# A change to a kernel

A Trainium2 kernel in raw Bass. Each change is traced through the code before it is run; then its result is given, and at the end why.

## The inputs

From the reference program:

~~~python
D_MODEL = 1024
BATCH = 1
SEQ = 512
DEPTH = 2
HEAD_DIM = 64
A_HEADS = 8
A_KV_HEADS = 2
A_GROUP = A_HEADS // A_KV_HEADS
A_WINDOW = 128
A_BLOCK = 128
A_BAND_BLOCKS = 3
B_HEADS = 8
GRID_W = 64
B_MAX_ROWS = 8
B_WIN_C = 16
B_QBLOCK_C = 16
B_KBAND_C = 32
FFN_HIDDEN = -(-8 * D_MODEL // (3 * 256)) * 256
ROPE_THETA = 10000.0
EPS = 1e-6
NEG = -1e30
A_Q_W = A_HEADS * HEAD_DIM
A_KV_W = A_KV_HEADS * HEAD_DIM
B_W = B_HEADS * HEAD_DIM
IN_WIDTHS = [A_Q_W, A_KV_W, A_KV_W, B_W, B_W, B_W, D_MODEL, D_MODEL]
IN_COLS = sum(IN_WIDTHS)
IN_SPLITS = np.cumsum(IN_WIDTHS)[:-1].tolist()
RET_HEADS = 4
RET_HEAD_DIM = 128
RET_WIDTH = RET_HEADS * RET_HEAD_DIM
RET_CHUNK = 128
ROPE_BASE = 10000.0
HGRN_HEADS = 4
HGRN_HEAD_DIM = 128
HGRN_WIDTH = HGRN_HEADS * HGRN_HEAD_DIM
HGRN_CHUNK = 32
CONV_WIDTH = 512
CONV_KERNEL = 31
N_BRANCH = 3
D_FF = 2816
FFN_CONV_KERNEL = 3
ALPHA = (2.0 * DEPTH) ** 0.25
BETA = (8.0 * DEPTH) ** -0.25
LN_EPS = 1e-5
D_IN = sum(IN_SEGMENTS)
def setup_inputs(seed=0):
    out = dict(first_inputs(seed))
    for name, value in second_inputs(seed + 1).items():
        if name != "x":
            out[name + "_2"] = value
    return out
def setup_inputs(seed=0):
    import zlib
    import numpy as np
    out = dict(_drawn_inputs(seed))
    spreads = {}
    factors = {'attn_norm_g': 2.806,
     'q_norm_a': 8.0,
     'k_norm_a': 8.0,
     'sink_a': 8.0,
     'q_norm_b': 6.513,
     'k_norm_b': 6.383,
     'conv_ln_g_2': 2.845,
     'conv_ln_b_2': 2.936}
    for name, (base, spread) in spreads.items():
        noise = np.random.default_rng([zlib.crc32(name.encode()), seed]).standard_normal(out[name].shape)
        drawn = base * np.exp(spread * noise) if base else spread * noise
        out[name] = __import__('jax').numpy.asarray(drawn.astype(out[name].dtype))
    for name, factor in factors.items():
        out[name] = (out[name] * factor).astype(out[name].dtype)
    return out
~~~

## The kernel

This version passes the check below. Parts that the changes do not touch are left out, as marked.

~~~python
import collections
import itertools
import numpy as np
import concourse.bass as bass
from concourse import mybir
P = 128
SEQ = 512
TT = SEQ // P
D = 1024
DC = D // P
DEPTH = 2
PANEL = 2048
RAW_SLOTS = 3
HI_SLOTS = 2
LINE = 256
EPS1 = 1e-6
EPS2 = 1e-5
NEG = -1e30
ALPHA = (2.0 * DEPTH) ** 0.25
FFN_CHUNKS = 22
FFN_PARTS = ((0, 8), (8, 8), (16, 6))
FFN_PANELS = FFN_CHUNKS + 4 * len(FFN_PARTS)
A_HEADS = 8
REL_ROW, REL_ROWS, REL_PAD = 31, 15, 16
CONV_K = 31
LEVELS = (1, 2, 4, 8, 16, 32, 64)
# ... lines 27 to 29 left out
ALU = mybir.AluOpType
ACT = mybir.ActivationFunctionType
# ... lines 32 to 34 left out
def offsets(widths):
    out, at = {}, 0
    for k, w in widths.items():
        out[k] = at
        at += w
    return out, at
# ... lines 41 to 43 left out
LEAD_PANELS, LEAD_SPLIT = 2, 5
X_PARTS = 4
Z_FIRST = ((0, 1), (4, 5), (2, 3))
class Steps:
    def __init__(self, sems, known):
        self.sems, self.known = sems, known
        self.count, self.found = {e: 0 for e in sems}, {}
    def mark(self, eng, *names):
        self.count[eng] += 1
        for name in names:
            assert name not in self.found, name
            self.found[name] = (eng, self.count[eng])
        return self.sems[eng], 1
    def after(self, *name):
        if self.known is None:
            return self.sems["pe"], 1
        eng, count = self.known[name]
        return self.sems[eng], count
class Ring:
    def __init__(self, n, first=0):
        self.n, self.first, self.i, self.owner, self.slot, self.prev = n, first, 0, {}, {}, {}
    def take(self, name):
        s = self.first + self.i % self.n
        self.i += 1
        assert name not in self.slot, name
        self.slot[name], self.prev[name] = s, self.owner.get(s)
        self.owner[s] = name
class Schedule:
    def __init__(self):
        self.items, self.loads, self.splits = [], [], 0
        self.wide, self.small, self.long = Ring(3, 0), Ring(4, 3), Ring(1, 7)
        self.tmp = {}
        self.last_use = {}
        self.planned = []
        self.panels = 0
    def add(self, *item):
        self.items.append(item)
    def load_ahead(self, n):
        while self.panels < min(n + RAW_SLOTS, len(self.planned)):
            src, words = self.planned[self.panels]
            self.loads.append(("w", src, words, self.panels))
            self.panels += 1
    def split_ahead(self, n):
        while self.splits < min(n + 1, len(self.planned)):
            self.round_next()
            self.rest_next()
    def round_next(self):
        self.add("round", self.splits, self.planned[self.splits][1])
    def rest_next(self):
        self.add("rest", self.splits, self.planned[self.splits][1])
        self.splits += 1
    def begin(self, n):
        self.load_ahead(n)
        self.split_ahead(n)
    def bias(self, l, h):
        self.loads.append(("bias", (l, h), 0, None))
    def ada_rows(self, l, j):
        if j == 0:
            self.loads.append(("cond", l, 0, None))
        self.loads.append(("ada", (l, j), 0, None))
# ... lines 104 to 125 left out
                def piece(i=i, cc=cc, job=job, k0=k0):
                    if i == 0 and k0 == 0:
                        self.begin(n)
                    if k0 == 0:
                        self.wide.take(job)
                    self.add("mm", n, width, [(k, cc, job) for k in range(k0, min(nk, k0 + size))], nk, rhs)
                    if i == 0 and k0 == 0:
                        self.split_ahead(n + 1)
                    if then and k0 + size >= nk:
                        then(job)
                yield piece
    def temp(self, ring, n, name):
        self.tmp.setdefault(ring, Ring(n)).take(name)
    def bank(self, job):
        return next(r.slot[job] for r in (self.wide, self.small, self.long) if job in r.slot)
    def before(self, name):
        return next(r.prev[name] for r in (self.wide, self.small, self.long, *self.tmp.values()) if name in r.slot)
def plan_panels(s, per_layer, narrow):
    for l in range(DEPTH):
        for i in range(per_layer):
            s.planned.append((l * per_layer + i, narrow.get(i, PANEL)))
PANELS1, PANELS2, ADA_PANELS = 63, 82, 24
NARROW_WORDS = FFN_PARTS[-1][1] * 256
PROJ_WORDS = 4 * 256
def rms_sum(s, l, w, c):
    if c > 0:
        s.temp("sq", 2, ("sq", l, w, c))
    s.add("ssq", l, w, c)
def rms_chunk(s, l, w, c):
    s.add("h", l, w, c)
    rms_sum(s, l, w, c)
def rms_root(s, l, w):
    s.small.take(("ss", l, w))
    s.add("rstd", l, w)
# ... lines 160 to 182 left out
        def evacuate(c):
            if c == 5 or c >= 14:
                s.temp("vf", 2, ("vf", l, c))
            else:
                s.temp("sq", 2, ("sq", l, c))
                s.temp("qn", 4, ("qn", l, c))
            s.add("evz", l, c)
        def head_sum(c):
            if c == 5 or c >= 14:
                s.small.take(("vt", l, c))
                s.add("vt", l, c)
                return
            s.small.take(("ss", l, c))
            s.temp("rs", 2, ("rs", l, c))
            s.add("ss", l, c)
            if c < 5:
                s.small.take(("rot", l, c))
                s.temp("t1", 2, ("t1", l, c))
                s.add("rot", l, c)
        def head_scale(c):
            if c < 5:
                s.temp("t2", 1, ("t2", l, c))
                s.add("rope", l, c)
            elif 5 < c < 14:
                s.add("scale", l, c)
        def finish(*cs):
            for c in cs:
                head_sum(c)
            for c in cs:
                head_scale(c)
# ... lines 213 to 226 left out
        def gap(pieces=1):
            for _ in range(pieces):
                if todo:
                    todo.pop(0)()
        def paced(slots):
            total, done = len(todo), 0
            for i in range(1, slots + 1):
                while done < -(-total * i // slots):
                    gap()
                    done += 1
                yield
            while True:
                yield
# ... lines 240 to 254 left out
            def then(job):
                evacuate(job[2])
                lag.append(job[2])
                if len(lag) > 1:
                    head_sum(lag[-2])
                if len(lag) > 2:
                    head_scale(lag[-3])
# ... lines 262 to 266 left out
        def bias_pair(g):
            for h in (2 * g, 2 * g + 1):
                s.temp("bm", 2, ("bm", l, h))
                s.add("bias", l, h)
            if g < 7:
                load_bias_pair(g + 1)
        def load_bias_pair(g):
            for h in (2 * g, 2 * g + 1):
                s.temp("bias", 2, ("bias", l, h))
                s.bias(l, h)
# ... lines 277 to 322 left out
    def gated(job):
        s.temp("sg", 2, ("sg", l, br, job[3]))
        s.add("evgate", l, br, job[3])
    def mixed(job):
        c = job[3]
        if br == 0:
            s.temp("ym", 8, ("ym", l, c))
        else:
            s.temp("mt", 2, ("mt", l, br, c))
        s.add("evmix", l, br, c)
# ... lines 333 to 341 left out
def mixer_panels():
    def head(q, k, v, g, i):
        return [("z", (q, i), (k, i)), ("z", (v, i), (g, i))]
    def conv(c):
        return [("z", ("ca", c), ("cb", c))]
    def mixed(br, cg, qs=(0, 1)):
        return [(kind, br, 4 * cg + 2 * q) for q in qs for kind in ("gate", "yp")]
    ret = [head("rq", "rk", "rv", "rg", i) for i in range(4)]
    hgrn = [head("gq", "gf", "gi", "gg", i) for i in range(4)]
    heads = conv(0) + ret[0] + ret[1] + conv(1) + ret[2] + ret[3]
    heads += hgrn[0] + conv(2) + hgrn[1] + hgrn[2] + conv(3) + hgrn[3]
    return heads, mixed(0, 0) + mixed(0, 1) + mixed(1, 0) + mixed(1, 1), mixed(2, 0) + mixed(2, 1)
# ... lines 354 to 366 left out
MIX_FROM = (0, 4, 8)
TAPS_FIRST = (0, 0, 0)
def out_stages(s, n, l, column, between=lambda: None, halfway=None):
    for p in range(4):
        def evict(c):
            s.add("evout", l, c)
            column(c)
        def middle():
            if p == 2:
                halfway()
            evict(2 * p)
# ... lines 378 to 412 left out
            def evict(c):
                s.add("evdown", l, part, c)
                if last and column:
                    column(c)
            def middle():
                if p == 2:
                    halfway()
                evict(2 * p)
# ... lines 421 to 473 left out
        def step():
            group = chain.pop(0) if chain else ()
            for item in group:
                run(item)
            return group
        def gap(free):
            for _ in range(taps_beside(step(), free)):
                if conv:
                    run(conv.pop(0))
        def finish(branch, h):
            while any(item[2:4] == (branch, h) and item[0] not in ("orec", "oend") for group in chain for item in group):
                step()
        def follow(*groups):
            if chain and chain[-1][0][0] == "orec":
                orec, oend = chain.pop()
                groups = groups[:1] + (groups[1] + (orec,), groups[2], groups[3] + (oend,)) + groups[4:]
            chain.extend(groups)
# ... lines 491 to 506 left out
                def item(kind, *more):
                    return (kind, l, b, i, *more)
# ... lines 509 to 518 left out
        def gated(job):
            s.temp("sg", 2, ("sg",) + job[1:])
            s.add("evgate", *job[1:])
        def mixed(job):
            _, _, br, c = job
            if br == 0:
                s.temp("ym", 8, ("ym", l, c))
            else:
                s.temp("mt", 2, ("mt", l, br, c))
            s.add("evmix", l, br, c)
# ... lines 529 to 559 left out
                    then(job)
            else:
                for j, piece in enumerate(s.lazy_product(n, nk, 256, cols, rhs, then)):
                    piece()
                    if l == 0 and i == 1 and j == 0:
                        s.add("setup")
                    if l == 0 and i == 2 and j == 0:
                        s.add("sines")
                    if i <= len(heads + gates):
                        gap(TAPS_FIRST[i] if l == 0 and i < len(TAPS_FIRST) else 3 if kind == "z" else 2)
            n += 1
        out_end, ffn_end = n + 4, n + 4 + FFN_PANELS
        n = out_stages(s, n, l, lambda c: ln_column(s, out_end, l, "mix", c), halfway=lambda: ln_half(s, l, "mix"))
        layer_norm_stages(s, l, "mix", (l, "ffn"))
        if l + 1 < DEPTH:
            s.add("tables", l + 1)
        n = ffn_stages(s, n, l, lambda c: ln_column(s, ffn_end, l, "ffn", c), halfway=lambda: ln_half(s, l, "ffn"))
        layer_norm_stages(s, l, "ffn", (l + 1, "mix") if l + 1 < DEPTH else None)
    return s
def closing_hooks(s, l, w, nk, p, middle):
    if p == 0:
        return {}
    if p < 3:
        return {nk: middle}
    def gathered():
        s.small.take(("mn", l, w))
        s.small.take(("ss", l, w))
        middle()
    def close_six():
        s.add("lngather", l, w)
        s.add("lnsix", l, w)
    return {nk: gathered, nk + nk // 2 + 1: close_six}
def ln_half(s, l, w):
    s.small.take(("mh", l, w))
    s.add("lnhalf", l, w)
SQUARED = (0, 1, 4, 2, 3, 5)
def ln_column(s, n, l, w, c):
    for i in {4: (0, 1), 5: (2, 3)}.get(c, ()):
        s.add("lnc", l, w, i)
    for i in {4: (0, 1, 4), 5: (2, 3, 5), 6: (6,), 7: (7,)}.get(c, ()):
        if i > 0:
            s.temp("lsq", 5, ("lsq", l, w, i))
        s.add("lnsq", l, w, i)
    if c == 5:
        s.add("lnshift", l, w, 6)
        s.add("lnshift", l, w, 7)
    if c == 6:
        s.split_ahead(n)
def layer_norm_stages(s, l, w, after):
    s.temp("rs", 2, ("rs", l, w))
    s.add("lnend", l, w)
    if after:
        s.round_next()
    for k in range(DC):
        if after:
            s.temp("hf", 2, ("hf", *after, k))
# ... lines 616 to 618 left out
    if after:
        s.add("lnlo", *after, DC - 1)
        s.rest_next()
def psum_banks(nc):
    return [nc.psum_tensor(f"bank{b}", [P, 512], F32) for b in range(8)]
class Map:
    def __init__(self, nc, tag, at, end):
        self.nc, self.tag, self.at, self.end = nc, tag, at, end
    def put(self, name, shape, dtype=F32, size=4):
        words = int(np.prod(shape[1:]))
        t = self.nc.alloc_sbuf_tensor_at(f"{name}_{self.tag}", shape, dtype, offset=self.at)
        self.at += (words * size + 31) // 32 * 32
        assert self.at <= self.end, (name, self.at, self.end)
        return t
    def line(self):
        self.at = -(-self.at // LINE) * LINE
    def region(self, nbytes):
        r = Map(self.nc, self.tag, self.at, self.at + nbytes)
        self.at += nbytes
        assert self.at <= self.end, (self.at, self.end)
        return r
    def again(self, start, end):
        return Map(self.nc, self.tag, start, end)
def perm_out(ap):
    return ap.rearrange("p (c r) -> p r c", r=8)
def token_tiles(t):
    if t == 0:
        return (1, 0), 384
    if t == TT - 1:
        return (3, 2), 0
    return (t - 1, t, t + 1), 128
STEPS = tuple((g, t) for g in range(8) for t in range(TT))
HALF = len(STEPS) // 2
def pair(i):
    g, t = STEPS[i]
    return (2 * g, 2 * g + 1), t
class Common:
    def __init__(self, nc, tag, s, steps, keep, mem, landed):
        self.nc, self.tag, self.s, self.steps, self.keep, self.landed = nc, tag, s, steps, keep, landed
        at = mem.at
        self.raw = [mem.put(f"raw{i}", [P, PANEL]) for i in range(RAW_SLOTS)]
        over = mem.again(at, mem.at)
        self.wlo = [over.put(f"wlo{i}", [P, PANEL], R32) for i in range(RAW_SLOTS)]
        self.whi = [mem.put(f"whi{i}", [P, PANEL], R32) for i in range(HI_SLOTS)]
        self.Hhi = mem.put("Hhi", [P, DC, SEQ], R32)
        self.Hlo = mem.put("Hlo", [P, DC, SEQ], R32)
    def reuse(self, eng, name):
        prev = self.s.before(name)
        if prev is not None:
            eng.wait_ge(*self.steps.after("free", prev))
# ... lines 669 to 685 left out
    def split_hi(self, act, n, words):
        act.wait_ge(self.landed[n % RAW_SLOTS], 16 * (n // RAW_SLOTS + 1))
        if n >= HI_SLOTS:
            act.wait_ge(*self.steps.after(*self.s.last_use[n - HI_SLOTS]))
        self.nc.scalar.activation(self.whi[n % HI_SLOTS][:, 0:words], self.raw[n % RAW_SLOTS][:, 0:words],
                                  ACT.Copy).then_inc(*self.steps.mark("act", ("whi", n)))
    def split_lo(self, dve, n, words):
        dve.wait_ge(*self.steps.after("whi", n))
        self.nc.vector.tensor_tensor(self.wlo[n % RAW_SLOTS][:, 0:words], self.raw[n % RAW_SLOTS][:, 0:words],
                                     self.whi[n % HI_SLOTS][:, 0:words].bitcast(F32),
                                     ALU.subtract).then_inc(*self.steps.mark("dve", ("wlo", n)))
    def products(self, pe, seen, n, width, pieces, nk, rhs):
        whi = self.whi[n % HI_SLOTS][:, 0:PANEL].rearrange("p (k n) -> p k n", n=width)
# ... lines 699 to 736 left out
    def out_of(self, job):
        return self.bank[self.s.bank(job)]
    def slot(self, ring, name):
        return self.s.tmp[ring].slot[name]
    def root(self, act, dve, job, rs, scale, eps):
        nc, steps = self.nc, self.steps
        tile = self.rs[self.slot("rs", rs)][:]
        if act is not None:
            self.reuse(act, rs)
            act.wait_ge(*steps.after(*job))
            nc.scalar.activation(tile, self.out_of(job)[:], ACT.Sqrt, bias=self.keep.eps[eps][:, 0:1],
                                 scale=scale).then_inc(*steps.mark("act", ("root",) + rs, ("free", job)))
        if dve is not None:
            dve.wait_ge(*steps.after("root", *rs))
            nc.vector.reciprocal(tile, tile).then_inc(*steps.mark("dve", ("recip",) + rs))
        return tile
def gate_stage(k, act, l, br, c):
    s, steps = k.s, k.steps
    job, sg = ("gate", l, br, c), ("sg", l, br, c)
    act.wait_ge(*steps.after(*job))
    k.reuse(act, sg)
    k.nc.scalar.activation(k.sg[k.slot("sg", sg)][:], k.out_of(job)[:], ACT.Sigmoid)\
        .then_inc(*steps.mark("act", sg, ("free", job)))
# ... lines 760 to 780 left out
def split_stage(k, eng, which, src, hi, lo, ready, name, frees):
    nc, steps = k.nc, k.steps
    if which == "act":
        eng.wait_ge(*steps.after(*ready))
        nc.scalar.activation(hi, src, ACT.Copy).then_inc(*steps.mark("act", ("hi",) + name))
    if which == "pool":
        eng.wait_ge(*steps.after("hi", *name))
        nc.gpsimd.tensor_tensor(lo, src, hi.bitcast(F32), ALU.subtract)\
            .then_inc(*steps.mark("pool", name, ("free", frees)))
def build_tables(nc, dve, act, steps, name, pos_i, inv, tmp, cos, sin, known_pos, parts=(0, 1)):
    TWO_PI = 2.0 * np.pi
# ... lines 792 to 794 left out
    MAGIC = 12582912.0
    ang, n, *rs = tmp
    if dve is not None:
# ... lines 798 to 803 left out
        for f in parts:
# ... lines 805 to 811 left out
            dve.wait_ge(*steps.after(name, f, 1))
            nc.vector.tensor_scalar(n, n, MAGIC, None, ALU.subtract).then_inc(*steps.mark("dve", (name, f, 2)))
            dve.wait_ge(*steps.after(name, f, 2))
            nc.vector.scalar_tensor_tensor(out=r, in0=n, scalar=-C1, in1=ang, op0=ALU.mult, op1=ALU.add)\
# ... lines 816 to 834 left out
    def __init__(self, nc, mem):
        mem.line()
        self.X = mem.put("X", [P, DC, SEQ])
        self.ident = mem.put("ident", [P, P])
        self.ones = mem.put("ones", [P, P])
        self.mod = mem.put("mod", [P, DEPTH, 48])
        self.eps = {EPS1: mem.put("eps1", [P, 1]), EPS2: mem.put("eps2", [P, 1])}
        mem.line()
def block_one(nc, io, known, banks, two):
    from contextlib import ExitStack
    s = schedule_one()
    with ExitStack() as ctx:
        def sem(name):
            return ctx.enter_context(nc.semaphore(name + "_1"))
# ... lines 849 to 859 left out
        k.bank = banks
# ... lines 861 to 871 left out
        QA, KD, VA = mem.put("QA", [P, 4, SEQ]), mem.put("KD", [P, 2, SEQ]), mem.put("VA", [P, TT, P])
# ... lines 873 to 876 left out
        QB, KB, VB = mem.put("QB", [P, 4, SEQ]), mem.put("KB", [P, 4, SEQ]), mem.put("VB", [P, TT, 4 * P])
# ... lines 878 to 884 left out
        k.rs = [qa, mem.put("rs", [P, SEQ])]
        def shared(name, start, count):
            m = mem.again(start, start + count * SEQ * 4)
            return [m.put(f"{name}{i}", [P, SEQ]) for i in range(count)]
# ... lines 889 to 903 left out
        after, mark, slot, reuse = steps.after, steps.mark, k.slot, k.reuse
        X = keep.X
# ... lines 906 to 910 left out
        def vcol(l, name, c=0):
            j = V1[name] + c
            return vec[:, l, j:j + 1]
        def ktile(t):
            return slice(t * P, (t + 1) * P)
        def invert(dve, l, c):
            r = k.rs[slot("rs", ("rs", l, c))][:]
            dve.wait_ge(*after("root", l, c))
            nc.vector.reciprocal(r, r).then_inc(*mark("dve", ("recip", l, c)))
            dve.wait_ge(*after("recip", l, c))
        def scores_of(l, h, t):
            return sc[slot("sc", ("sc", l, h, t))][:, 0:len(token_tiles(t)[0]) * P]
        block = ctx.enter_context(nc.Block())
        @block.sync
        def _(sp):
            def load_bias(l, h):
                reuse(sp, ("bias", l, h))
                base = REL_PAD + (l * 8 + h - A_HEADS) * REL_ROWS * REL_ROW + 7 * REL_ROW - 16
                for r in range(8):
                    src = bass.AP(tensor=d["rel"].tensor, offset=base - REL_ROW * r,
                                  ap=[[1, 16], [REL_ROW, 8], [1, 48]])
                    sp.dma_start(rel[h % 2][r:P:8], src).then_inc(bias_landed[h % 2], 16)
            sp.dma_start(vec[:], d["vec1"]).then_inc(gain_landed, 16)
            def load_x(i):
                cs = slice(i * DC // X_PARTS, (i + 1) * DC // X_PARTS)
                sp.dma_start(X[:, cs], d["x"][:, cs]).then_inc(x_landed[i], 16)
                if i == X_PARTS - 1:
                    for dst, src in ((keep.ones[:], d["ones"]), (keep.eps[EPS1][:], d["eps1"])):
                        sp.dma_start(dst, src).then_inc(const_landed, 16)
            def load_masks():
                sp.dma_start(maskA[:], d["maskA"]).then_inc(mask_landed, 16)
                sp.dma_start(maskB[:], d["maskB"]).then_inc(mask_landed, 16)
            def load_cond(l):
                sp.wait_ge(*after("m", l, DC - 1))
                sp.dma_start(cond[:], d["c"].partition_broadcast(P)).then_inc(cond_landed, 16)
            def load_ada(l, j):
                if j >= 2:
                    sp.wait_ge(*after("mod", l, 2 * (j - 2) + 1))
                if j == 1:
                    sp.wait_ge(*after("cond", l))
                sp.dma_start(ada[j % 2][:], d["wada"][l * ADA_PANELS + j]).then_inc(ada_landed[j % 2], 16)
# ... lines 952 to 997 left out
        def _(act):
# ... lines 999 to 1006 left out
            for kind, *a in s.items:
# ... lines 1008 to 1025 left out
                elif kind == "rstd":
# ... lines 1027 to 1032 left out
                    nc.scalar.activation(RX[:], k.out_of(("ss", l, w))[:], ACT.Sqrt, bias=keep.eps[EPS1][:, 0:1],
                                         scale=1.0 / D).then_inc(*mark("act", ("norm", l, w), ("free", ("ss", l, w))))
                elif kind == "h":
                    l, w, c = a
                    if l > 0 or w == "ffn":
                        act.wait_ge(*after("x", l, w, c))
                    elif c % (DC // X_PARTS) == 0:
                        act.wait_ge(x_landed[c * X_PARTS // DC], 16)
                    nc.scalar.activation(k.Hhi[:, c], X[:, c], ACT.Identity,
                                         scale=vcol(l, "attn_g" if w == "attn" else "ffn_g", c))\
# ... lines 1043 to 1089 left out
                elif kind == "evy":
# ... lines 1091 to 1094 left out
                    if c >= 4:
                        dst = k.Uhi[:, c].rearrange("p (r c) -> p c r", r=8)
                        src = y.rearrange("p (c r) -> p c r", r=8)
                    nc.scalar.activation(dst, src, ACT.Copy).then_inc(*mark("act", ("yhi", l, c)))
                elif kind == "evgate":
                    l, br, c = a
# ... lines 1101 to 1122 left out
        def _(dve):
            for kind, *a in s.items:
# ... lines 1125 to 1136 left out
                elif kind == "rstd":
# ... lines 1138 to 1142 left out
                    dve.wait_ge(*after("norm", l, w))
                    nc.vector.reciprocal(RX[:], RX[:]).then_inc(*mark("dve", ("rnorm", l, w)))
                elif kind == "h":
                    l, w, c = a
# ... lines 1147 to 1269 left out
                elif kind == "soft2":
# ... lines 1271 to 1274 left out
                    if i < HALF:
                        nc.vector.tensor_tensor(den[:, i % 2], den[:, i % 2], es[:, i % 2], ALU.add)\
                            .then_inc(*mark("dve", ("den", l, i)))
                        dve.wait_ge(*after("den", l, i))
                    nc.vector.reciprocal(rec[:, i % 2], den[:, i % 2]).then_inc(*mark("dve", ("rec", l, i)))
                elif kind == "evy":
                    l, c = a
# ... lines 1282 to 1345 left out
        def _(pe):
            seen = set()
            for kind, *a in s.items:
# ... lines 1349 to 1352 left out
                elif kind == "rstd":
# ... lines 1354 to 1356 left out
                    reuse(pe, ("ss", l, w))
                    pe.wait_ge(*after("sqsum", l, w, DC - 1))
                    nc.tensor.matmul(k.out_of(("ss", l, w))[:], keep.ones[:], qa[:], start=True, stop=True)\
                        .then_inc(*mark("pe", ("ss", l, w)))
# ... lines 1361 to 1436 left out
def block_two(nc, io, known, banks, ctx):
    s = schedule_two()
    def sem(name):
        return ctx.enter_context(nc.semaphore(name + "_2"))
# ... lines 1441 to 1446 left out
    k.bank = banks
# ... lines 1448 to 1470 left out
    ON = mem.put("ON", [P, SEQ])
    AT = mem.put("AT", [P, 1280])
    RQ, RK = ([mem.put(f"{n}{i}", [P, SEQ]) for i in range(2)] for n in ("RQ", "RK"))
    k.sq = [mem.put(f"sq{i}", [P, SEQ]) for i in range(2)]
    k.rs = [mem.put(f"rs{i}", [P, SEQ]) for i in range(2)]
# ... lines 1476 to 1481 left out
    TL = mem.again(um.at - SEQ * 4, um.at).put("TL", [P, SEQ])
    hf = [mem.again(ulow + i * SEQ * 4, ulow + (i + 1) * SEQ * 4).put(f"hf{i}", [P, SEQ]) for i in range(2)]
    PAD = CONV_K - 1
# ... lines 1485 to 1501 left out
    after, mark, slot, reuse = steps.after, steps.mark, k.slot, k.reuse
    cq = vf[0]
    X, nv, act_e, ng, nt = keep.X, nc.vector, nc.scalar, nc.gpsimd, nc.tensor
    ring = dict(RQ=RQ, RK=RK, VV=VV, GG=GG, FT=FT, st=st, vf=vf, qf=qf, qr=qr, hf=hf, sq=k.sq, rs=k.rs, fs=fs,
                lsq=k.sq + more_sq, fa=fa, silu=silu, fw=fw, fv=fv)
    NCONST2 = 4
    def buf(name):
        return ring[name[0]][slot(name[0], name)][:]
    def vcol(l, name, c=0):
        j = V2[name] + c
        return vec[:, l, j:j + 1]
    def modcol(l, j):
        return keep.mod[:, l, j:j + 1]
    NORMS = {(0, "mix"): (0, "ln1", 0, 24), (0, "ffn"): (1, "ln2", 1, 0), (1, "mix"): (2, "ln1", 1, 24)}
    def normed(l, w, part, c):
        return coef[:, NORMS[l, w][0], part, c:c + 1]
    def tile(t, n=1):
        return slice(t * P, (t + n) * P)
    def halves(ap, L):
        return ap.rearrange("p (b two l) -> p b two l", two=2, l=L)
    tl_at, at = {}, 0
    for L in LEVELS[1:] + (128,):
        tl_at[L] = at
        at += SEQ // L
    def totals(l, h, L):
        return buf(("FT", l, "h", h)) if L == 1 else TL[:, tl_at[L]:tl_at[L] + SEQ // L]
    def at_col(j):
        return (0, 512, 896, 1152)[j]
    def residual(l, w, c):
        if l == 0 and w == "mix":
            nv.tensor_scalar(X[:, c], X[:, c], ALPHA, None, ALU.mult).then_inc(*mark("dve", ("scaled", l, w, c)))
        else:
            by = (l, "mix") if w == "ffn" else (l - 1, "ffn")
            nv.tensor_scalar(X[:, c], X[:, c], normed(*by, 2, c), normed(*by, 3, c), ALU.mult, ALU.add)\
                .then_inc(*mark("dve", ("scaled", l, w, c)))
    def shift_column(dve, ready, l, w, c):
        dve.wait_ge(*after(*ready))
        dve.wait_ge(*after("mh", l, w))
        names = [("free", ("mh", l, w))] if c == DC - 1 else []
        nv.scalar_tensor_tensor(out=X[:, c], in0=k.out_of(("mh", l, w))[:], scalar=-2.0 / D, in1=X[:, c],
                                op0=ALU.mult, op1=ALU.add).then_inc(*mark("dve", ("xs", l, w, c), *names))
    def sp_lead(sp, n):
        kind, src, words, panel = s.lead_loads[n]
        sp.dma_start(k.raw[panel % RAW_SLOTS][:, 0:words], d["w2"][src, :, 0:words]).then_inc(landed[panel % RAW_SLOTS], 16)
    def sp_work(sp):
        loads = [(vec[:], d["vec2"]), (invt[:], d["inv128"]), (pos_i[:], d["pos2"].partition_broadcast(P)),
                 (center[:], d["center"])]
        assert len(loads) == NCONST2
        for dst, src in loads:
            sp.dma_start(dst, src).then_inc(const_landed, 16)
        k.load_panels(sp, d["w2"])
        for c in range(DC):
            sp.wait_ge(*after("xn", DEPTH - 1, "ffn", c))
            sp.dma_start(d["out"][:, c], X[:, c]).then_inc(out_landed, 16)
        sp.wait_ge(out_landed, 16 * DC)
    def pool_work(pool):
        for kind, *a in s.items:
            if kind == "tables":
                l = a[0]
                if l > 0:
                    pool.wait_ge(*after("xc", l - 1, "mix", DC - 1))
                pool.dma_start(decay[:], d["decay"]).then_inc(table_landed, 16)
                pool.dma_start(level[:], d["level"]).then_inc(table_landed, 16)
            elif kind == "pad":
                l = a[0]
                if l > 0:
                    pool.wait_ge(*after("xr", l - 1, "ffn", DC - 1))
                ng.memset(Up[:, :, 0:PAD], 0.0).then_inc(*mark("pool", ("pad", l)))
            elif kind in ("evout", "evdown") and 1 <= a[-1] <= 3 and (kind == "evout" or a[1] == len(FFN_PARTS) - 1):
# ... lines 1571 to 1588 left out
            elif kind == "lnend":
                l, w = a
                pool.wait_ge(*after("ms", l, w))
                for c in range(1, DC - 1):
                    ng.tensor_tensor(X[:, c], X[:, c], msb[:], ALU.subtract).then_inc(*mark("pool", ("xm", l, w, c)))
            elif kind == "rrot":
                l, b, h, t = a
# ... lines 1596 to 1638 left out
    def act_work(act, items):
        for kind, *a in items:
# ... lines 1641 to 1646 left out
            elif kind == "sines":
                act.wait_ge(const_landed, 16 * NCONST2)
                act.wait_ge(*after("lbdiff"))
                act_e.activation(lb[:, 1], lb[:, 1], ACT.Sigmoid).then_inc(*mark("act", ("lb1",)))
                act_e.activation(oml[:, 1], oml[:, 1], ACT.Sigmoid, scale=-1.0).then_inc(*mark("act", ("oml1",)))
                build_tables(nc, None, act, steps, "tab2", None, None, [t[:] for t in tab_tmp], cos[:], sin[:], None)
            elif kind == "evp":
# ... lines 1654 to 1656 left out
                if t == "ca":
                    act.wait_ge(*after("pad", l))
                    act_e.activation(Up[:, i, PAD:], z, ACT.Copy).then_inc(*mark("act", ("ca", l, i), ("free", job)))
                elif t == "gf":
                    ft, rk = ("FT", l, "h", i), ("RK", l, "h", i)
                    if l == 1 and i == 0:
                        act.wait_ge(*after("oml1"))
                    reuse(act, ft)
                    act_e.activation(buf(ft), z, ACT.Sigmoid).then_inc(*mark("act", ("f sig", l, i)))
                    reuse(act, rk)
                    act_e.activation(buf(rk), z, ACT.Sigmoid, scale=-1.0)\
# ... lines 1668 to 1671 left out
                    act.wait_ge(*after("k sig", l, i))
                    act_e.activation(buf(rk), buf(rk), ACT.Copy, scale=oml[:, l, i:i + 1]).then_inc(*mark("act", rk))
                elif t in ("rq", "rk"):
                    qf_, qr_ = ("qf", l, t, i), ("qr", l, t, i)
                    half = P // 2
                    reuse(act, qr_)
                    act_e.activation(buf(qr_)[0:half], z[half:P], ACT.Copy, scale=-1.0)\
                        .then_inc(*mark("act", ("qr low", l, t, i)))
                    act_e.activation(buf(qr_)[half:P], z[0:half], ACT.Copy).then_inc(*mark("act", qr_))
                    reuse(act, qf_)
                    act_e.activation(buf(qf_), z, ACT.Copy).then_inc(*mark("act", qf_, ("free", job)))
                elif t in ("rv", "gi"):
                    name = ("vf", l, t, i)
                    reuse(act, name)
                    act_e.activation(buf(name), z, ACT.Copy).then_inc(*mark("act", name, ("free", job)))
                else:
                    names = [("st", l, t, i)] + ([("free", job)] if t == "cb" else [])
                    reuse(act, ("st", l, t, i))
                    act_e.activation(buf(("st", l, t, i)), z, ACT.Sigmoid).then_inc(*mark("act", *names))
            elif kind == "vt2":
                l, b, h = a
# ... lines 1693 to 1696 left out
            elif kind in ("rpv", "hpv"):
# ... lines 1698 to 1702 left out
                act_e.activation(buf(("sq", l, b, h)), k.out_of(job)[:], ACT.Square)\
                    .then_inc(*mark("act", ("sq", l, b, h)))
                act_e.activation(ON[:], k.out_of(job)[:], ACT.Copy).then_inc(*mark("act", ("on", l, b, h), ("free", job)))
            elif kind == "oss":
                l, b, h = a
# ... lines 1708 to 1713 left out
            elif kind == "csq":
                l = a[0]
                for c in range(4):
                    act.wait_ge(*after("cc", l, c))
                    reuse(act, ("sq", l, "c", c))
                    act_e.activation(buf(("sq", l, "c", c)), acc[:, c], ACT.Square)\
                        .then_inc(*mark("act", ("sq", l, "c", c)))
            elif kind == "css":
                l = a[0]
                k.root(act, None, ("css", l), ("rs", l), 1.0 / SEQ, EPS2)
            elif kind == "cfin":
                l, c = a
                act.wait_ge(*after("cf1", l, c))
                reuse(act, ("st", l, "cfin", c))
                act_e.activation(buf(("st", l, "cfin", c)), acc[:, c], ACT.Sigmoid, bias=vcol(l, "conv_beta", c))\
                    .then_inc(*mark("act", ("st", l, "cfin", c)))
                if c % 2 == 1:
                    for c in (c - 1, c):
                        split_stage(k, act, "act", acc[:, c], k.Uhi[:, 8 + c], k.Ulo[:, 8 + c], ("cf3", l, c),
                                    ("y", l, 8 + c, "split"), None)
            elif kind == "evgate":
                gate_stage(k, act, *a)
            elif kind == "evmix":
                if a[1:] == [2, 0]:
                    for c in (7, 11):
                        act.wait_ge(*after("y", a[0], c, "split"))
                mix_stage(k, act, "act", a[0], a[1], 2, a[2])
            elif kind == "lnsq":
                l, w, c = a
                dst = qa[:] if c == 0 else buf(("lsq", l, w, c))
                if c > 0:
                    reuse(act, ("lsq", l, w, c))
                act.wait_ge(*after("xc", l, w, c))
                act_e.activation(dst, X[:, c], ACT.Square).then_inc(*mark("act", ("lsq", l, w, c)))
                if c == 6:
                    i = 2 * l + (w == "ffn")
                    act_e.activation(idle_root[:, i:i + 1], keep.eps[EPS2][:, 0:1], ACT.Sqrt)\
                        .then_inc(*mark("act", ("root table", l, w)))
            elif kind == "lnend":
                l, w = a
                mn, rs = k.out_of(("mn", l, w))[:], ("rs", l, w)
                act.wait_ge(*after("mn", l, w))
                act_e.activation(m2[:], mn, ACT.Square, scale=1.0 / D).then_inc(*mark("act", ("m2", l, w)))
                act_e.activation(msb[:], mn, ACT.Copy, scale=1.0 / D).then_inc(*mark("act", ("ms", l, w), ("free", ("mn", l, w))))
                act.wait_ge(*after("var", l, w))
                act_e.activation(buf(rs), buf(rs), ACT.Sqrt, bias=keep.eps[EPS2][:, 0:1])\
                    .then_inc(*mark("act", ("root", l, w)))
            elif kind == "lnx":
                l, w, c, to = a
                act.wait_ge(*after("xr", l, w, c))
                if to:
                    act_e.activation(k.Hhi[:, c], X[:, c], ACT.Identity, bias=normed(l, w, 1, c),
                                     scale=normed(l, w, 0, c)).then_inc(*mark("act", ("hi", "h", *to, c)))
                    reuse(act, ("hf", *to, c))
                    act_e.activation(buf(("hf", *to, c)), X[:, c], ACT.Identity, bias=normed(l, w, 1, c),
                                     scale=normed(l, w, 0, c)).then_inc(*mark("act", ("hf", *to, c)))
                else:
                    act_e.activation(X[:, c], X[:, c], ACT.Identity, bias=vcol(l, "ln2_b", c),
                                     scale=vcol(l, "ln2_g", c)).then_inc(*mark("act", ("xn", l, w, c)))
            elif kind == "evfg" or kind == "evfu":
                l, c = a[0], a[-1]
                job, dst, ch = (("fg", l, c), ("fa", l, c), c) if kind == "evfg" else (("fu", l, c), ("fw", l, c), 22 + c)
                act.wait_ge(*after(*job))
                reuse(act, dst)
                act_e.activation(buf(dst), k.out_of(job)[:], ACT.Identity, bias=vcol(l, "fconv_b", ch),
                                 scale=vcol(l, "fconv_w", 3 * ch + 2)).then_inc(*mark("act", dst))
                if kind == "evfg":
                    act.wait_ge(*after("ft", l, "fa", c, 0))
                    reuse(act, ("fs", l, c))
                    act_e.activation(buf(("fs", l, c)), buf(dst), ACT.Sigmoid).then_inc(*mark("act", ("fs", l, c)))
                else:
                    u = c - FFN_PARTS[a[1]][0]
                    split_stage(k, act, "act", buf(("fv", l, c)), k.Uhi[:, u], k.Ulo[:, u], ("fv", l, c),
                                ("u", l, c), None)
    def dve_work(dve, items):
        for kind, *a in items:
            if kind == "rest":
                k.split_lo(dve, *a)
            elif kind == "setup":
# ... lines 1793 to 1795 left out
                j0, j1 = V2["lb0"], V2["lb1"]
                nv.tensor_tensor(lb[:, 1], vec[:, 0, j1:j1 + 4], vec[:, 0, j0:j0 + 4], ALU.subtract)\
                    .then_inc(*mark("dve", ("lbd0",)))
                nv.tensor_tensor(oml[:, 1], vec[:, 0, j1:j1 + 4], vec[:, 0, j0:j0 + 4], ALU.subtract)\
                    .then_inc(*mark("dve", ("lbdiff",)))
                for (l, w), (j, ln, to, m) in NORMS.items():
                    g, b = (vec[:, l, V2[ln + x]:V2[ln + x] + 8] for x in ("_g", "_b"))
                    scale, shift = keep.mod[:, to, m + 8:m + 16], keep.mod[:, to, m:m + 8]
                    nv.tensor_tensor(coef[:, j, 0], g, scale, ALU.mult).then_inc(*mark("dve", ("coef", j, 0)))
                    nv.tensor_tensor(coef[:, j, 1], b, scale, ALU.mult).then_inc(*mark("dve", ("coef", j, 1)))
                    nv.tensor_scalar(coef[:, j, 2], g, ALPHA, None, ALU.mult).then_inc(*mark("dve", ("coef", j, 2)))
                    nv.tensor_scalar(coef[:, j, 3], b, ALPHA, None, ALU.mult).then_inc(*mark("dve", ("coef", j, 3)))
# ... lines 1808 to 1861 left out
            elif kind == "cfin":
                l, c = a
                dve.wait_ge(*after("recip", "rs", l))
                names = [("cf1", l, c)] + ([("free", ("rs", l))] if c == 3 else [])
                nv.scalar_tensor_tensor(out=acc[:, c], in0=acc[:, c], scalar=vcol(l, "conv_g", c), in1=buf(("rs", l)),
# ... lines 1867 to 1908 left out
            elif kind == "oend":
                l, b, h = a
                rs = ("rs", l, b, h)
                dve.wait_ge(*after("on2", l, b, h))
                dve.wait_ge(*after("recip", *rs))
                nv.tensor_tensor(ON[:], ON[:], buf(rs), ALU.mult)\
                    .then_inc(*mark("dve", ("on3", l, b, h), ("free", rs)))
            elif kind == "level" or kind == "cross":
# ... lines 1917 to 1930 left out
                L = LEVELS[i - 1] if kind == "level" else (128, 256)[i]
# ... lines 1932 to 1982 left out
                    ready, name = ("xs", l, w, c), ("xc", l, w, c)
                dve.wait_ge(*after(*ready))
                dve.wait_ge(*after(*job))
                nv.scalar_tensor_tensor(out=X[:, c], in0=k.out_of(job)[:], scalar=g, in1=X[:, c], op0=ALU.mult,
                                        op1=ALU.add).then_inc(*mark("dve", name, ("free", job)))
            elif kind == "lnshift":
                l, w, c = a
                ready = ("xp", l, 1, c)
                if w == "mix":
                    ready = ("scaled", l, w, c)
                    residual(l, w, c)
                shift_column(dve, ready, l, w, c)
            elif kind == "lnc":
                l, w, c = a
                if c == 0:
                    dve.wait_ge(*after("sx", l, w, 3))
                nv.scalar_tensor_tensor(out=X[:, c], in0=k.out_of(("mh", l, w))[:], scalar=-2.0 / D, in1=X[:, c],
                                        op0=ALU.mult, op1=ALU.add).then_inc(*mark("dve", ("xc", l, w, c)))
            elif kind == "lnend":
                l, w = a
                rs = ("rs", l, w)
                reuse(dve, rs)
                dve.wait_ge(*after("m2", l, w))
                dve.wait_ge(*after("ss", l, w))
                nv.scalar_tensor_tensor(out=buf(rs), in0=k.out_of(("ss", l, w))[:], scalar=1.0 / D, in1=m2[:],
                                        op0=ALU.mult, op1=ALU.subtract)\
                    .then_inc(*mark("dve", ("var", l, w), ("free", ("ss", l, w))))
                dve.wait_ge(*after("ms", l, w))
                nv.tensor_tensor(X[:, 0], X[:, 0], msb[:], ALU.subtract).then_inc(*mark("dve", ("xm", l, w, 0)))
                dve.wait_ge(*after("root", l, w))
                nv.reciprocal(buf(rs), buf(rs)).then_inc(*mark("dve", ("recip", l, w)))
            elif kind == "lnx":
                l, w, c, to = a
                if c == 0:
                    dve.wait_ge(*after("recip", l, w))
                if c == DC - 1:
                    nv.tensor_tensor(X[:, c], X[:, c], msb[:], ALU.subtract).then_inc(*mark("dve", ("xm", l, w, c)))
                dve.wait_ge(*after("xm", l, w, c))
                names = [("xr", l, w, c)] + ([("free", ("rs", l, w))] if c == DC - 1 else [])
                nv.tensor_tensor(X[:, c], X[:, c], buf(("rs", l, w)), ALU.mult).then_inc(*mark("dve", *names))
            elif kind == "lnlo":
                l, w, c = a
                dve.wait_ge(*after("hf", l, w, c))
                nv.tensor_tensor(k.Hlo[:, c], buf(("hf", l, w, c)), k.Hhi[:, c].bitcast(F32), ALU.subtract)\
                    .then_inc(*mark("dve", ("h", l, w, c), ("free", ("hf", l, w, c))))
            elif kind == "evfg" or kind == "evfu":
                l, c = a[0], a[-1]
                job, dst, ch = (("fg", l, c), ("fa", l, c), c) if kind == "evfg" else (("fu", l, c), ("fw", l, c), 22 + c)
                y, z = buf(dst), k.out_of(job)
                dve.wait_ge(*after(*dst))
                for tap in (1, 0):
                    sh = 2 - tap
                    names = [("ft", l, dst[0], c, tap)] + ([("free", job)] if tap == 0 else [])
                    nv.scalar_tensor_tensor(out=y[:, sh:], in0=z[:, 0:SEQ - sh], scalar=vcol(l, "fconv_w", 3 * ch + tap),
                                            in1=y[:, sh:], op0=ALU.mult, op1=ALU.add).then_inc(*mark("dve", *names))
                    dve.wait_ge(*after("ft", l, dst[0], c, tap))
                if kind == "evfg":
                    reuse(dve, ("silu", l, c))
                    dve.wait_ge(*after("fs", l, c))
                    nv.tensor_tensor(buf(("silu", l, c)), y, buf(("fs", l, c)), ALU.mult)\
                        .then_inc(*mark("dve", ("silu", l, c), ("free", ("fs", l, c)), ("free", dst)))
                else:
                    reuse(dve, ("fv", l, c))
                    dve.wait_ge(*after("silu", l, c))
                    nv.tensor_tensor(buf(("fv", l, c)), y, buf(("silu", l, c)), ALU.mult)\
                        .then_inc(*mark("dve", ("fv", l, c), ("free", ("silu", l, c)), ("free", dst)))
    def pe_work(pe):
        seen = set()
        for kind, *a in s.items:
# ... lines 2052 to 2169 left out
            elif kind == "lnend":
# ... lines 2171 to 2173 left out
                nt.matmul(k.out_of(mn)[:], keep.ones[:], X[:, 7], start=False, stop=True, skip_group_check=True)\
                    .then_inc(*mark("pe", mn))
                pe.wait_ge(*after("lsq", l, w, 7))
                nt.matmul(k.out_of(ss)[:], keep.ones[:], buf(("lsq", l, w, 7)), start=False, stop=True,
# ... lines 2178 to 2181 left out
        def _(sp):
            sp_work(sp)
        @block.gpsimd
        def _(pool):
            pool_work(pool)
        @block.scalar
        def _(act):
            act_work(act, s.items)
        @block.vector
        def _(dve):
            dve_work(dve, s.items)
        @block.tensor
        def _(pe):
            pe_work(pe)
        return steps.found
    return BlockTwo(sp_lead, lambda act, c: act_work(act, s.lead[c]), lambda dve, c: dve_work(dve, s.lead[c]), run)
def constants():
# ... lines 2199 to 2201 left out
    def rotation(half):
        m = np.zeros((P, P), np.float32)
        for p in range(P):
            if p % (2 * half) < half:
                m[p + half, p] = -1.0
            else:
                m[p - half, p] = 1.0
        return m
    center = (np.eye(P) - 1.0 / P).astype(np.float32)
    def inv(half):
        f = np.power(np.float32(10000.0), -np.arange(half, dtype=np.float32) / np.float32(half)).astype(np.float32)
        return np.tile(f, P // half)[:, None].copy()
# ... lines 2214 to 2230 left out
def panel(w, rows, cols):
    nk, width = (rows[1] - rows[0]) // P, P * len(cols)
    part = w[rows[0]:rows[1]].reshape(nk, P, -1, P)[:, :, list(cols)]
    out = np.zeros((P, PANEL), np.float32)
    out[:, 0:nk * width] = part.transpose(1, 0, 2, 3).reshape(P, nk * width)
    return out
def rows_of(w, p):
    return np.ascontiguousarray(w[:, 2 * p * P:2 * (p + 1) * P].T.reshape(2, P, D).transpose(1, 0, 2))
def columns(v):
    return np.ascontiguousarray(v.reshape(-1, P).T)
def ffn_panels(gate_cols, up_cols, gate, up, down, out):
    for u0, nu in FFN_PARTS:
        for j in range(nu // 2):
            cs = (u0 + 2 * j, u0 + 2 * j + 1)
            out.append(panel(gate, (0, D), [c + gate_cols for c in cs]))
            out.append(panel(up, (0, D), [c + up_cols for c in cs]))
        for p in range(4):
            out.append(panel(down, (u0 * P, (u0 + nu) * P), (2 * p, 2 * p + 1)))
# ... lines 2249 to 2271 left out
    def both(v):
        return np.concatenate([v, v])[:, None]
# ... lines 2274 to 2292 left out
def declare(nc, arrays):
    d = {name: nc.dram_tensor(f"in_{name}", v.shape, mybir.dt.from_np(v.dtype), kind="ExternalInput").ap()
         for name, v in arrays.items()}
    d["out"] = nc.dram_tensor("out", (P, DC, SEQ), F32, kind="ExternalOutput").ap()
    return d
# ... lines 2298 to 2310 left out
def kernel(**inputs):
    import concourse.bacc as bacc
    from concourse.bass_utils import run_bass_kernel_spmd as run
    arrays = lay_out(inputs)
    def new():
        return bacc.Bacc("TRN2", target_bir_lowering=False, num_devices=1)
    known = program(new(), arrays, None)
    nc = new()
    program(nc, arrays, known)
    r = run(nc, [{f"in_{name}": v for name, v in arrays.items()}], core_ids=[0])
    out = r.results[0]["out"]
    return out.transpose(1, 0, 2).reshape(D, SEQ).T[None]
~~~

## The check

Each version is built for the chip and then run in the instruction-level simulator with its race detector on. The run must end, and the outputs must be finite and agree with the reference within bounds. A version can fail by a data race, a semaphore race, a deadlock, NaN or inf, wrong values, a read of memory that it has not written, or a refusal by the build. The simulator fills memory that was never written with NaN and refuses most reads of bytes that still belong to an earlier tile. The race detector takes semaphore waits and drains, with what follows from them, as order. Queue order serves between TensorE's matmuls and transposes, except in the row-tile case below; on another engine it does not order a compute instruction's write after an earlier compute instruction's read, whatever the distance. It also counts as data races, when nothing orders them, two engines on one PSUM bank and 32-partition quadrant, reads included; two matmuls from different row tiles of one tiling mode into one bank and quadrant; and two Pool instructions in which different Q7 cores both read or both write the same 16 partitions, the cores being counted from each operand's start partition. A wait on an engine's compute instruction covers its earlier compute instructions. Most reads of SBUF or PSUM bytes last written under another tensor's name are refused, padding included.

## Change 1, to the kernel above

~~~diff
--- before.py
+++ after.py
@@ -584,6 +584,7 @@
     def gathered():
         s.small.take(("mn", l, w))
         s.small.take(("ss", l, w))
+        s.small.take(("rb", l, w))
         middle()
     def close_six():
         s.add("lngather", l, w)
@@ -1540,6 +1541,9 @@
         names = [("free", ("mh", l, w))] if c == DC - 1 else []
         nv.scalar_tensor_tensor(out=X[:, c], in0=k.out_of(("mh", l, w))[:], scalar=-2.0 / D, in1=X[:, c],
                                 op0=ALU.mult, op1=ALU.add).then_inc(*mark("dve", ("xs", l, w, c), *names))
+    def center_column(l, w, c, *names):
+        nv.scalar_tensor_tensor(out=X[:, c], in0=k.out_of(("mn", l, w))[:], scalar=-1.0 / D, in1=X[:, c],
+                                op0=ALU.mult, op1=ALU.add).then_inc(*mark("dve", ("xm", l, w, c), *names))
     def sp_lead(sp, n):
         kind, src, words, panel = s.lead_loads[n]
         sp.dma_start(k.raw[panel % RAW_SLOTS][:, 0:words], d["w2"][src, :, 0:words]).then_inc(landed[panel % RAW_SLOTS], 16)
@@ -1754,7 +1758,7 @@
                 mn, rs = k.out_of(("mn", l, w))[:], ("rs", l, w)
                 act.wait_ge(*after("mn", l, w))
                 act_e.activation(m2[:], mn, ACT.Square, scale=1.0 / D).then_inc(*mark("act", ("m2", l, w)))
-                act_e.activation(msb[:], mn, ACT.Copy, scale=1.0 / D).then_inc(*mark("act", ("ms", l, w), ("free", ("mn", l, w))))
+                act_e.activation(msb[:], mn, ACT.Copy, scale=1.0 / D).then_inc(*mark("act", ("ms", l, w)))
                 act.wait_ge(*after("var", l, w))
                 act_e.activation(buf(rs), buf(rs), ACT.Sqrt, bias=keep.eps[EPS2][:, 0:1])\
                     .then_inc(*mark("act", ("root", l, w)))
@@ -2007,19 +2011,19 @@
                 nv.scalar_tensor_tensor(out=buf(rs), in0=k.out_of(("ss", l, w))[:], scalar=1.0 / D, in1=m2[:],
                                         op0=ALU.mult, op1=ALU.subtract)\
                     .then_inc(*mark("dve", ("var", l, w), ("free", ("ss", l, w))))
-                dve.wait_ge(*after("ms", l, w))
-                nv.tensor_tensor(X[:, 0], X[:, 0], msb[:], ALU.subtract).then_inc(*mark("dve", ("xm", l, w, 0)))
+                center_column(l, w, 0)
                 dve.wait_ge(*after("root", l, w))
-                nv.reciprocal(buf(rs), buf(rs)).then_inc(*mark("dve", ("recip", l, w)))
+                reuse(dve, ("rb", l, w))
+                nv.reciprocal(k.out_of(("rb", l, w))[:], buf(rs)).then_inc(*mark("dve", ("recip", l, w), ("free", rs)))
             elif kind == "lnx":
                 l, w, c, to = a
                 if c == 0:
                     dve.wait_ge(*after("recip", l, w))
                 if c == DC - 1:
-                    nv.tensor_tensor(X[:, c], X[:, c], msb[:], ALU.subtract).then_inc(*mark("dve", ("xm", l, w, c)))
+                    center_column(l, w, c, ("free", ("mn", l, w)))
                 dve.wait_ge(*after("xm", l, w, c))
-                names = [("xr", l, w, c)] + ([("free", ("rs", l, w))] if c == DC - 1 else [])
-                nv.tensor_tensor(X[:, c], X[:, c], buf(("rs", l, w)), ALU.mult).then_inc(*mark("dve", *names))
+                names = [("xr", l, w, c)] + ([("free", ("rb", l, w))] if c == DC - 1 else [])
+                nv.tensor_tensor(X[:, c], X[:, c], k.out_of(("rb", l, w))[:], ALU.mult).then_inc(*mark("dve", *names))
             elif kind == "lnlo":
                 l, w, c = a
                 dve.wait_ge(*after("hf", l, w, c))
~~~

### Trace

1. Hunks, in order.
 - `gathered()` adds `s.small.take(("rb", l, w))`: a third job from the small ring (4 banks, numbers 3 to 6) after `mn` and `ss`.
 - `center_column` is new: a DVE `scalar_tensor_tensor` that reads the `mn` PSUM bank and X[:, c], writes X[:, c] and marks ("xm", l, w, c).
 - ACT `lnend`: the `msb` copy loses its ("free", mn) mark and keeps ("ms", l, w).
 - DVE `lnend`: the wait on ("ms", l, w) goes; column 0 is centered from the `mn` bank; the reciprocal now writes the `rb` bank, after `reuse`, and marks ("free", rs).
 - DVE `lnx`: column 7 is centered from `mn` and marks ("free", mn); the product reads `rb`, and c = 7 marks ("free", rb).

2. Ring slots. `Ring(4, 3)` gives bank 3 + i % 4. `ln_half` takes `mh` at i, then `gathered` takes `mn` at i+1, `ss` at i+2 and `rb` at i+3. With i = 0 mod 4 these are banks 3, 4, 5, 6, four different banks. If nothing else is taken between them, no clash arises inside one norm. The takes printed between are none; those in `out_stages` and `ffn_stages` are partly left out. `rb`'s previous owner is the small job four takes back, the one before `mh`. `reuse(dve, ("rb", l, w))` waits for that owner's free mark, and that owner is older than the whole norm, so its free can come without `rb`. No cycle shows in the printed lines.

3. Names. Is any mark made twice or lost? ("free", rs) moves from the lnx product at c = 7 to the reciprocal: one mark per (l, w). ("free", mn) moves from ACT to DVE column 7: one mark. ("free", rb) is new, once per (l, w). ("recip", l, w), ("xm", l, w, 0) and ("xm", l, w, 7) keep one mark each, and Pool still marks ("xm", l, w, c) for c = 1 to 6. `Steps.mark` asserts stay satisfied.

4. Operand legality. `center_column` has one PSUM input (`mn`) and one SBUF input (X), with an immediate scalar; the lnx product has X from SBUF and `rb` from PSUM. The Trainium skill's PSUM page allows a VectorE instruction at most one PSUM tensor input, which holds in each. The reciprocal writes fp32 words to PSUM, the 4-byte dtype required. GpSimd still reads only `msb` in SBUF. The arithmetic is the same: X - mn/D in place of X - msb.

5. Early release of `rs`. Does anyone read buf(rs) after the reciprocal? The lnx product now reads `k.out_of(("rb", l, w))[:]`, and ACT's Sqrt is before the reciprocal, by `dve.wait_ge(*after("root", l, w))`. The next writer goes through `reuse` on rs. No later reader remains in the printed lines, so this is closed.

6. Writing order of `rb`. Who writes the bank before the first read? The reciprocal on DVE, all [P, 512]; lnx at c = 0 has `dve.wait_ge(*after("recip", l, w))`. Columns 1 to 7 on the same queue come after that wait. ("free", rb) at c = 7 is on DVE, and a wait on it covers the seven earlier reads.

7. The `mn` bank, step by step. PE writes it last with the X[:, 7] matmul and marks `mn`. ACT then runs
 `act.wait_ge(*after("mn", l, w))`,
 `act_e.activation(m2[:], mn, ACT.Square, scale=1.0 / D)` marking ("m2", l, w),
 `act_e.activation(msb[:], mn, ACT.Copy, scale=1.0 / D)` marking ("ms", l, w).
Both read the `mn` bank on all 128 partitions. Let the ACT count be N at m2; then ms is N+1 and root N+2.

8. DVE beside it. `reuse(dve, rs)`; wait m2, that is act >= N; wait ss; then the variance reads the `ss` bank and `m2`; then `center_column(l, w, 0)` reads the `mn` bank. Is the read of `mn` by DVE ordered after ACT's second read, N+1? Before the change, `dve.wait_ge(*after("ms", l, w))` gave act >= N+1, though DVE did not then touch `mn` at all. That line is removed. The last ACT value DVE has waited for is N, which covers m2 and what came before it, not the copy at N+1.

9. Could another wait supply it? `after("ss", l, w)` is a PE mark; PE's ss matmul waits for ("lsq", l, w, 7) from ACT, which precedes `lnend` on the ACT queue and so is below N. The wait in `reuse(dve, rs)` concerns an older rs job. `after("root", l, w)` is N+2 and would cover ms, but it stands after `center_column`. In the other direction, ACT's copy at N+1 waits for nothing from DVE: ACT's wait on `var` comes after the copy, and `var` precedes the centering on DVE anyway. Neither access is ordered against the other.

10. Consequence. ACT's copy and DVE's column 0 centering both read one PSUM bank, all four quadrants. Once m2 is marked, ACT issues the copy, while DVE runs the variance and goes to the centering. The PSUM page says that two engines in one bank and quadrant raise a collision, reads against reads included. The check counts unordered accesses of this sort as a data race. It is met first at l = 0, w = "mix", and again at each of the four norms. Even where the variance happens to outlast the copy, no semaphore gives that order.

11. Column 7. lnx at c = 0 has waited for the reciprocal, and the reciprocal for root (N+2), so the copy at N+1 is covered. That read of `mn` is ordered. ("free", mn) at DVE column 7 therefore also stands for ACT's two reads, and a later PE write waiting on it is safe.

12. X[:, 0] itself. The wait on ss together with the lsq marks covers ACT's square of column 0. Closed.

13. Weighing. Slots, names, legality and the rb reads close. One fault remains: the removed wait on ms leaves ACT's `msb` copy and DVE's `center_column(l, w, 0)` on the `mn` bank without order, on every schedule. The forecast is a data race of the PSUM bank kind.

Verdict before the run: it fails with a data race (chance of passing: 4 in 100).

### Result

The version failed with a data race.

~~~text
PsumBankConflict: PSUM bank conflict (core 0): DVE READ(bank6) and the earlier Activation READ(bank6) both use PSUM bank 6, partitions 0-31, and nothing orders them: the earlier instruction is Activation instruction #948 and engine DVE is only synchronized with Activation instructions through #947.
Prior Instruction I-15066 : ACT Activation out=[dt.float32@msb_b2_121_set:[[512, 128], [1, 512]]] in=[dt.float32@bank6_set:[[512, 128], [1, 512]], 0, 0.0009765625, 0] func=ActivationFunctionType.Copy  update:S[act_steps_2]++1
Current Instruction I-17528 : DVE TensorScalarPtr out=[dt.float32@X_keep_49_set:[[4096, 128], [1, 512]]] in=[dt.float32@bank6_set:[[512, 128], [1, 512]], -0.0009765625, dt.float32@X_keep_49_set:[[4096, 128], [1, 512]]] op0=AluOpType.mult reverse0=False op1=AluOpType.add reverse1=False apply_transpose=False is_tensor_scalar_addr=False is_scalar_tensor_tensor=True is_tensor_tensor_scan=False negate_second_output=False  update:S[dve_steps_2]++1
~~~

## Trying a fix

Steps 8 to 10 found this fault. Activation #948 is the `msb` copy, N+1; #947 is the square marking m2, N, the last that DVE waited for. DVE's read of bank6, scale -0.0009765625, is `center_column(l, w, 0)`. The repair must restore a wait on ms before it.

~~~diff
--- before.py
+++ after.py
@@ -2012,4 +2012,5 @@
                                         op0=ALU.mult, op1=ALU.subtract)\
                     .then_inc(*mark("dve", ("var", l, w), ("free", ("ss", l, w))))
+                dve.wait_ge(*after("ms", l, w))
                 center_column(l, w, 0)
                 dve.wait_ge(*after("root", l, w))
~~~

The wait covers both ACT reads of the `mn` bank before DVE reads it, in all four norms. Column 7 is already behind the wait on root. No deadlock arises, since ACT's copy precedes its wait on `var`, which DVE has issued by then. The remaining risk is the longer small ring: the extra `rb` take shifts the banks of later jobs, and left-out takes or reuses could expose a second fault. The printed marks give no sign of one. Chance of passing: 88 in 100.

The patched version passed the check.

The run confirms that the restored wait removes the race and that the `rb` slot and the moved free marks pass the check; the patched version was not run on a chip. The patch cures the fault with one wait. It need not be a wait on ms: the wait on root, moved before the centering, would cover the copy too, since root follows it on ACT's queue and needs only `var` from DVE. It gives up the overlap of column 0's centering with the `msb` copy. The centering from `mn` and the reciprocals in `rb` stay, and the printed code shows no other place to mend.

## Why change 1 failed

The deciding rule stands in the check and on the Trainium skill's PSUM page: two engines on one bank and quadrant at the same time collide, reads included, and the check asks for an order between them. Before the change, column 0's centering read `msb` and X in SBUF and not the bank, and the wait on ms stood before it. On a chip that error needs overlap in time. The variance runs between m2 and the centering, and whether the copy has finished by then is not settled: not run.

The trace in hindsight. Steps 7 to 9 hold and decided the case. Step 10's norm, l = 0 "mix", is not named by the message; that it is the first met is likely. Step 2's banks 3, 4, 5, 6 were an example with i = 0 mod 4; in the reported norm `mn` has bank 6, so by the ring `ss` has 3 and `rb` 4. Step 2 also rested on unseen takes in `out_stages` and `ffn_stages`. The patched version settles for the check the doubts about the `rb` slot, its free marks and the early release of `rs`.

To carry over. When a read moves from an SBUF copy to the PSUM bank it was copied from, and the reader is another engine than the copying one, check that their accesses to that bank and quadrant are ordered, one way or the other, even if both are reads; a wait on the instruction before the copy does not cover the copy.
